# A change to a kernel

A Trainium2 kernel in raw Bass. Each change is traced through the code before it is run; then its result is given, and at the end why.

## The inputs

From the reference program:

~~~python
D_MODEL = 1024
BATCH = 1
SEQ = 1024
DEPTH = 1
N_MIXERS = 2
MLA_HEADS = 16
Q_LORA = 384
KV_LORA = 256
QK_NOPE = 64
QK_ROPE = 32
V_HEAD = 64
ROPE_THETA = 10000.0
Q_BLOCK = 128
MLA_IN = Q_LORA + KV_LORA + QK_ROPE
POOL_WINDOWS = (2, 4, 8, 16)
POOL_GROUPS = len(POOL_WINDOWS)
POOL_GROUP_DIM = D_MODEL // POOL_GROUPS
MOE_GROUPS = 4
EXPERTS_PER_GROUP = 8
N_EXPERTS = MOE_GROUPS * EXPERTS_PER_GROUP
MOE_TOP_K = 2
EXPERT_FF = D_MODEL // 4
DN_ALPHA = (2.0 * DEPTH) ** 0.25
DN_BETA = (8.0 * DEPTH) ** -0.25
LN_EPS = 1e-5
RMS_EPS = 1e-6
N_MLA_LAYERS = (DEPTH + N_MIXERS - 1) // N_MIXERS
N_POOL_LAYERS = DEPTH // N_MIXERS
kernel_name = 'hybrid_mla_pool_hmoe_deepnorm_adaln'
_drawn_inputs = setup_inputs
def setup_inputs(seed: int = 0) -> dict:
    key = jax.random.key(seed)
    ks = jax.random.split(key, 24)
    f32 = jnp.float32
    def nrm(k, shape, scale):
        return jax.random.normal(k, shape, f32) * scale
    offsets = jax.random.randint(ks[2], (BATCH, 1), 0, 1024, dtype=jnp.int32)
    positions = (offsets + jnp.arange(SEQ, dtype=jnp.int32)[None, :]).astype(jnp.int32)
    return {
        'x': nrm(ks[0], (BATCH, SEQ, D_MODEL), 1.0),
        'c': nrm(ks[1], (BATCH, D_MODEL), 1.0),
        'positions': positions,
        'w_mod': nrm(ks[3], (DEPTH, D_MODEL, 6 * D_MODEL), 0.5 * D_MODEL ** -0.5),
        'b_mod': nrm(ks[4], (DEPTH, 6 * D_MODEL), 0.01),
        'ln_g': 1.0 + nrm(ks[5], (DEPTH, 2, D_MODEL), 0.02),
        'ln_b': nrm(ks[6], (DEPTH, 2, D_MODEL), 0.01),
        'w_in': nrm(ks[7], (N_MLA_LAYERS, D_MODEL, MLA_IN), D_MODEL ** -0.5),
        'q_norm_g': 1.0 + nrm(ks[8], (N_MLA_LAYERS, Q_LORA), 0.02),
        'kv_norm_g': 1.0 + nrm(ks[9], (N_MLA_LAYERS, KV_LORA), 0.02),
        'w_uq': nrm(ks[10], (N_MLA_LAYERS, Q_LORA, MLA_HEADS * (QK_NOPE + QK_ROPE)), Q_LORA ** -0.5),
        'w_ukv': nrm(ks[11], (N_MLA_LAYERS, KV_LORA, MLA_HEADS * (QK_NOPE + V_HEAD)), KV_LORA ** -0.5),
        'w_o': nrm(ks[12], (N_MLA_LAYERS, MLA_HEADS * V_HEAD, D_MODEL), DN_BETA * (MLA_HEADS * V_HEAD) ** -0.5),
        'w_pool': nrm(ks[13], (N_POOL_LAYERS, POOL_GROUPS, POOL_GROUP_DIM, POOL_GROUP_DIM), DN_BETA * POOL_GROUP_DIM ** -0.5),
        'pool_scale': 1.0 + nrm(ks[14], (N_POOL_LAYERS, D_MODEL), 0.1),
        'w_group_router': nrm(ks[15], (DEPTH, D_MODEL, MOE_GROUPS), D_MODEL ** -0.5),
        'b_group_router': nrm(ks[16], (DEPTH, MOE_GROUPS), 0.01),
        'w_expert_router': nrm(ks[17], (DEPTH, D_MODEL, N_EXPERTS), D_MODEL ** -0.5),
        'b_expert_router': nrm(ks[18], (DEPTH, N_EXPERTS), 0.01),
        'w_gate': nrm(ks[19], (DEPTH, N_EXPERTS, D_MODEL, EXPERT_FF), D_MODEL ** -0.5),
        'w_up': nrm(ks[20], (DEPTH, N_EXPERTS, D_MODEL, EXPERT_FF), D_MODEL ** -0.5),
        'w_down': nrm(ks[21], (DEPTH, N_EXPERTS, EXPERT_FF, D_MODEL), DN_BETA * EXPERT_FF ** -0.5),
    }
def setup_inputs(seed=0):
    import zlib
    import numpy as np
    out = dict(_drawn_inputs(seed))
    spreads = {}
    factors = {'b_mod': 4.036,
     'ln_b': 3.02,
     'q_norm_g': 8.0,
     'kv_norm_g': 6.839,
     'b_group_router': 7.327,
     'b_expert_router': 5.462}
    for name, (base, spread) in spreads.items():
        noise = np.random.default_rng([zlib.crc32(name.encode()), seed]).standard_normal(out[name].shape)
        drawn = base * np.exp(spread * noise) if base else spread * noise
        out[name] = __import__('jax').numpy.asarray(drawn.astype(out[name].dtype))
    for name, factor in factors.items():
        out[name] = (out[name] * factor).astype(out[name].dtype)
    return out
~~~

## The kernel

This version passes the check below. Parts that the changes do not touch are left out, as marked.

~~~python
from contextlib import ExitStack
import numpy as np
import concourse.bass as bass
from concourse import mybir
F32, F32R, BF16, I32, U32 = mybir.dt.float32, mybir.dt.float32r, mybir.dt.bfloat16, mybir.dt.int32, mybir.dt.uint32
ALU = mybir.AluOpType
ACT = mybir.ActivationFunctionType
AX = mybir.AxisListType
P = 128
D = 1024
S = 1024
T = S // P
KD = D // P
H = 16
QL, KVL, NOPE, ROPE, VH = 384, 256, 64, 32, 64
HR = ROPE // 2
ZW = QL + KVL + ROPE
QH = NOPE + ROPE
KVH = NOPE + VH
G, EPG = 4, 8
E = G * EPG
FF = 256
TOPK = 2
TILES_MAX = E + TOPK * S // P
LOOP_TABLE = TILES_MAX + 4
# ... lines 26 to 35 left out
def build_trunk(nc, x, c, positions, w_mod, b_mod, ln_g, ln_b, w_in, q_norm_g, kv_norm_g, w_uq, w_ukv, w_o,
# ... lines 37 to 41 left out
    with ctx:
        def sb(name, shape, dt=F32):
            return ctx.enter_context(nc.sbuf_tensor(name, shape, dt))
        def sem(name):
            return ctx.enter_context(nc.semaphore(name))
        PS = ctx.enter_context(nc.psum_tensor("banks", [P, 8, 512], F32))
# ... lines 48 to 55 left out
        reg_x = region("reg_x", T * D)
# ... lines 57 to 59 left out
        reg_lat = region("reg_lat", 5 * D)
        reg_work = region("reg_work", 11264)
        reg_klo = region("reg_klo", 2 * S)
        x_tok = reg_x[:].rearrange("p (t d) -> p t d", t=T)
# ... lines 64 to 67 left out
        acc = reg_mod[:]
# ... lines 69 to 73 left out
        at = [0]
# ... lines 75 to 78 left out
        win_sb = work(KD * ZW).rearrange("p (k n) -> p k n", k=KD)
        MOD_BUFS = 4
        mod_w = [reg_up[:, i * 2 * D:(i + 1) * 2 * D] for i in range(MOD_BUFS)]
# ... lines 82 to 84 left out
        k_rot = work(T * ROPE).rearrange("p (t r) -> p t r", t=T)
        rope_k = work(4 * T * HR).rearrange("p (a t r) -> p a t r", a=4, t=T)
        at[0] = 0
        work(4 * S)
        kT_hi = [parts_at(f"kT_hi{i}", "reg_work", i * S, [P, S]) for i in range(2)]
# ... lines 90 to 96 left out
        probs = [work(S) for _ in range(2)]
        pT = [work(S).rearrange("p (b q) -> p b q", b=T) for _ in range(2)]
        at[0] = 0
        work(2 * D)
        oT_hi = [parts_at(f"oT_hi{i}", "reg_work", i * D, [P, KD, P]) for i in range(2)]
        oT_lo = [parts_at(f"oT_lo{i}", "reg_mod", i * D, [P, KD, P]) for i in range(2)]
        wo_hi = parts_at("wo_hi", "reg_up", 0, [P, KD, D])
        wo_lo = parts_at("wo_lo", "reg_x", 0, [P, KD, D])
        h2T = work(D).rearrange("p (k q) -> p k q", k=KD)
# ... lines 106 to 109 left out
        at[0] = 0
# ... lines 111 to 114 left out
        sil = [work(FF) for _ in range(2)]
# ... lines 116 to 127 stand in the diff
        wdn = [reg_mod[:, KD * 2 * FF:KD * 2 * FF + 2 * D].rearrange("p (k n) -> p k n", k=2),
               reg_up[:, KD * 2 * FF:KD * 2 * FF + 2 * D].rearrange("p (k n) -> p k n", k=2)]
        y_at = [reg_x[:, i * D:(i + 1) * D] for i in range(8)] + [reg_up[:, i * D:(i + 1) * D] for i in range(8)]
        ya, yb = y_at[0::2], y_at[1::2]
        ident = sb("ident", [P, P])
# ... lines 133 to 137 left out
        iota_row = sb("iota_row", [P, P])
        iota_tiles = sb("iota_tiles", [P, T])
        row_id = sb("row_id", [P, TOPK * T])
        freq = sb("freq", [P, HR])
        c_col = sb("c_col", [P, KD])
# ... lines 143 to 165 left out
        w_rt = sb("w_rt", [P, KD, G + E])
        b_rt = sb("b_rt", [P, G + E])
        logits = sb("logits", [P, T, G + E])
# ... lines 169 to 184 left out
        wts = sb("wts", [P, TOPK, T])
# ... lines 186 to 188 left out
        tile_end = sb("tile_end", [P, E])
# ... lines 190 to 193 left out
        slot_w = sb("slot_w", [P, LOOP_TABLE])
        past = sb("past", [P, LOOP_TABLE])
        slot_in = sb("slot_in", [P, TOPK, T])
        slot_dv = sb("slot_dv", [P, TOPK, T])
        idx_f = sb("idx_f", [P, LOOP_TABLE])
        idx_u = sb("idx_u", [P, LOOP_TABLE], U32)
# ... lines 200 to 213 stand in the diff
        c_ready = sem("c_ready")
        ld_win = sem("ld_win")
        ld_up = sem("ld_up")
# ... lines 217 to 222 left out
        z_out = sem("z_out")
# ... lines 224 to 228 left out
        znT_out = sem("znT_out")
        ang_done = sem("ang_done")
        trig_done = sem("trig_done")
        krot_done = sem("krot_done")
        krT_done = sem("krT_done")
        krT_out = sem("krT_out")
        krT_lo = sem("krT_lo")
# ... lines 236 to 238 left out
        oT_rest = sem("oT_rest")
# ... lines 240 to 253 left out
        ld_ln2 = sem("ld_ln2")
        ld_xs = [sem(f"ld_xs{i}") for i in range(2)]
        oT_done = sem("oT_done")
        oT_out = sem("oT_out")
        yo_done = sem("yo_done")
        yo_used = sem("yo_used")
# ... lines 260 to 265 left out
        h2T_out = sem("h2T_out")
        lg_done = sem("lg_done")
        lg_out = sem("lg_out")
        rt_exp_in = sem("rt_exp_in")
        rt_exp = sem("rt_exp")
        member_done = sem("member_done")
# ... lines 272 to 278 stand in the diff
        ld_gu = [sem(f"ld_gu{i}") for i in range(2)]
# ... lines 280 to 309 left out
        PROJ = 8
# ... lines 311 to 318 stand in the diff
            sp.dma_start(w_rt[:, :, 0:G], w_gr[0].rearrange("(k p) n -> p k n", p=P)).then_inc(ld_small, 16)
# ... lines 320 to 341 stand in the diff
            sp.dma_start(wuq_sb, w_uq[0].rearrange("(k p) n -> p k n", p=P)).then_inc(ld_up, 16)
            sp.dma_start(wukv_sb, w_ukv[0].rearrange("(k p) n -> p k n", p=P)).then_inc(ld_up, 16)
# ... lines 344 to 346 left out
            sp.dma_start(Ga, ln_g[0, 0:1, :].broadcast_to([P, D])).then_inc(ld_ln, 16)
            sp.dma_start(Ba, ln_b[0, 0:1, :].broadcast_to([P, D])).then_inc(ld_ln, 16)
            for t in range(T):
                if t >= 2:
                    sp.wait_ge(std_in, t - 1)
                sp.dma_start(xs[t % 2], x_t[:, t, :]).then_inc(ld_xs[t % 2], 16)
# ... lines 353 to 357 left out
            sp.wait_ge(tiles_known, 1)
# ... lines 359 to 367 left out
            def refill(i, b, both):
# ... lines 369 to 373 left out
                sp.wait_ge(ye_done, i * 2 + (b + 1))
# ... lines 375 to 384 stand in the diff
            with sp.Fori(0, rounds_less) as i:
                for b in range(2):
# ... lines 387 to 392 stand in the diff
                    sp.dma_start(dst[t], y_rows[a * S + t * P:a * S + (t + 1) * P, :]).then_inc(ld_y[t], 16)
# ... lines 394 to 398 left out
        def _(pe):
            def mm(o, a, b, start, stop):
                return nc.tensor.matmul(o, a, b, start=start, stop=stop, skip_group_check=True)
            pe.wait_ge(consts, 1)
            def xT_group(g):
                half, k = g // KD, g % KD
                pe.wait_ge(ld_x[half], 16)
# ... lines 406 to 413 left out
            pe.wait_ge(mod_done, KD)
# ... lines 415 to 419 left out
            pe.wait_ge(ld_win, 16)
            pe.wait_ge(xT_out, KD)
            def z_tile(t):
                b = 2 * (t % 2)
                if t >= 2:
                    pe.wait_ge(z_out, t - 1)
                for lo, hi in ((0, 512), (512, ZW)):
                    for k in range(KD):
                        ins = mm(PS[:, b + lo // 512, 0:hi - lo], hT[:, k, t * P:(t + 1) * P],
                                 win_sb[:, k, lo:hi], k == 0, k == KD - 1)
                ins.then_inc(z_done, 1)
            def zn_tile(t):
                pe.wait_ge(zn_done, t + 1)
                if t >= 1:
                    pe.wait_ge(znT_out, t)
                for j in range(5):
                    bank, off = (4, j) if j < 3 else (5, j - 3)
                    ins = nc.tensor.transpose(PS[:, bank, off * P:(off + 1) * P], zs[t % 2][:, j * P:(j + 1) * P], ident[:])
                ins.then_inc(znT_done, 1)
            z_tile(0)
# ... lines 440 to 456 stand in the diff
                return mm(o, a_lo, b_hi, False, stop)
# ... lines 458 to 463 stand in the diff
                    pe.wait_ge(proj_out, hn * PROJ + m)
                    if m == 0 or m > 4:
                        pe.wait_ge(lo_out, hn * 4 + max(m - 4, 0))
                half = m % 2
                if m < 2:
                    for t in range(4):
                        for k in range(3):
                            ins = mm(PS[:, bank, t * QH:(t + 1) * QH], qlatT[:, k, (half * 4 + t) * P:(half * 4 + t + 1) * P],
                                     wuq_sb[:, k, bass.ds(hn * QH, QH)], k == 0, k == 2)
                elif m < 4:
                    for t in range(4):
                        for k in range(2):
                            ins = mm(PS[:, bank, t * KVH:(t + 1) * KVH], kvlatT[:, k, (half * 4 + t) * P:(half * 4 + t + 1) * P],
                                     wukv_sb[:, k, bass.ds(hn * KVH, KVH)], k == 0, k == 1)
                elif m < 6:
                    pe.sem_inc(k_turn, 1)
                    for t in range(4):
                        ins = nc.tensor.transpose(PS[0:NOPE, bank, t * P:(t + 1) * P], k_h[:, half * 4 + t, :], ident[:])
                else:
                    if m == 6:
                        pe.wait_ge(q_rot, hn + 1)
                    for t in range(4):
                        ins = nc.tensor.transpose(PS[0:QH, bank, t * P:(t + 1) * P], q_h[:, half * 4 + t, :], ident[:])
                ins.then_inc(proj_done, 1)
# ... lines 488 to 521 left out
            def head(h, hp, first, nxt):
                for i in range(T):
# ... lines 524 to 530 left out
                    elif not first:
                        turn(h - 1, T - 1)
                    if i >= 2:
# ... lines 534 to 542 stand in the diff
                for q in range(2):
# ... lines 544 to 549 left out
            pe.wait_ge(mod_done, MOD_STEPS)
            def mod_row(m):
                sec, half = (2, 4, 3, 5)[m // 2], m % 2
# ... lines 553 to 559 left out
            def turn_o(t):
                for half in range(2):
                    if t >= 1:
                        pe.wait_ge(oT_rest, 2 * t - 1 + half)
                    for k in range(4):
# ... lines 565 to 607 stand in the diff
                for u in range(t + 1):
                    mm(PS[:, 0, t * E:(t + 1) * E], before_bf[:] if u == t else ones_bf[:], member[:, u, :], u == 0, u == t)
# ... lines 610 to 621 stand in the diff
                pe.wait_ge(gathered[b], i * 16 + 16)
                if not (isinstance(i, int) and i == 0 and b == 0):
# ... lines 624 to 662 left out
            turn_hidden(rounds, 1)
# ... lines 664 to 670 stand in the diff
                half, k = g // KD, g % KD
                act.wait_ge(xT_done, g + 1)
                nc.scalar.activation(hT[:, k, half * 512:(half + 1) * 512], PS[:, 4 + g % 4, :], ACT.Identity,
                                     bias=mod_cols[:, k:k + 1], scale=mod_cols[:, KD + k:KD + k + 1]).then_inc(xT_out, 1)
# ... lines 675 to 680 stand in the diff
                act.wait_ge(ms_done, 2 * t + 1)
# ... lines 682 to 686 left out
                for j in range(5):
                    src = PS[:, 4, j * P:(j + 1) * P] if j < 3 else PS[:, 5, (j - 3) * P:(j - 2) * P]
                    dst = qlatT[:, j, t * P:(t + 1) * P] if j < 3 else kvlatT[:, j - 3, t * P:(t + 1) * P]
# ... lines 690 to 702 stand in the diff
                ts = slice(half * 4, half * 4 + 4)
                if m < 2:
                    ins = nc.scalar.activation(q_h[:, ts, :], PS[:, bank, 0:4 * QH].rearrange("p (t d) -> p t d", t=4), ACT.Copy)
                elif m < 4:
                    src = PS[:, bank, :].rearrange("p (t d) -> p t d", t=4)
                    nc.scalar.activation(k_h[:, ts, :], src[:, :, 0:NOPE], ACT.Copy)
                    ins = nc.scalar.activation(v_h[hp][:, ts, :], src[:, :, NOPE:], ACT.Copy)
                elif m < 6:
                    ins = nc.scalar.activation(kT_hi[hp][0:NOPE, half * 512:(half + 1) * 512], PS[0:NOPE, bank, :], ACT.Copy)
                else:
                    ins = nc.scalar.activation(qT_hi[hp][0:QH, half * 512:(half + 1) * 512], PS[0:QH, bank, :], ACT.Copy, scale=SCALE)
                ins.then_inc(proj_out, 1)
# ... lines 715 to 722 left out
            def head(h, hp, nxt):
                for i in range(T):
# ... lines 725 to 727 left out
                    if nxt and i < 4:
                        copy_out(i, h + 1, 1 - hp)
                    if not nxt:
# ... lines 731 to 737 stand in the diff
                for q in range(2):
# ... lines 739 to 756 stand in the diff
                    act.wait_ge(h2T_done, 2 * t + half + 1)
# ... lines 758 to 764 stand in the diff
            act.wait_ge(table_done, 1)
            rounds = act.value_load(rounds_i[0:1, 0:1], min_val=T - 1, max_val=TILES_MAX // 2 - 1)
            def rows_out(i, b):
                act.wait_ge(xgT_done, i * 2 + (b + 1))
                nc.scalar.activation(xgT[b][:, 0:4, :], PS[:, 0, :].rearrange("p (k q) -> p k q", k=4), ACT.Copy).then_inc(xgT_outA, 1)
# ... lines 770 to 787 left out
        def _(dve):
            links = [0]
            def then(ins):
                links[0] += 1
# ... lines 792 to 803 stand in the diff
                dve.wait_ge(ld_mod[n % MOD_BUFS], 16 * (n // MOD_BUFS + 1))
                if n >= 1:
                    dve.wait_ge(mod_done, n)
                dve_.scalar_tensor_tensor(out=a, in0=mod_w[n % MOD_BUFS], scalar=c_act[:, k:k + 1], in1=a,
                                          op0=ALU.mult, op1=ALU.add).then_inc(mod_done, 1)
            for n in range(KD):
                mod_step(n)
# ... lines 811 to 819 stand in the diff
            then(dve_.tensor_scalar(turns[:], ang[:], float(1.0 / TWO_PI), ROUND, ALU.mult, ALU.add))
# ... lines 821 to 828 left out
            for t in range(T):
# ... lines 830 to 835 left out
                dve_.tensor_copy(zs[t % 2][:, 0:QL + KVL], z_flat[:, 0:QL + KVL]).then_inc(z_out, 1)
# ... lines 837 to 857 left out
            def rest(m, hn, hp):
                dve.wait_ge(proj_out, hn * PROJ + (m + 1))
                half, bank = m % 2, proj_bank(hn, m)
                cols = slice(half * 512, (half + 1) * 512)
# ... lines 862 to 893 left out
            for q in range(2):
                dve_.tensor_tensor(kT_lo[q][NOPE:QH, :], probs[0][NOPE:QH, :], kT_hi[q][NOPE:QH, :].bitcast(F32),
                                   ALU.subtract).then_inc(krT_lo, 1)
# ... lines 897 to 906 left out
            def oT_rests(t):
                for half in range(2):
                    ks = slice(half * 4, half * 4 + 4)
                    dve.wait_ge(oT_out, 2 * t + half + 1)
                    if t >= 2 and half == 0:
                        dve.wait_ge(yo_done, t - 1)
                    dve_.tensor_tensor(oT_lo[t % 2][:, ks, :], PS[:, half, :].rearrange("p (k q) -> p k q", k=4),
                                       oT_hi[t % 2][:, ks, :].bitcast(F32), ALU.subtract).then_inc(oT_rest, 1)
# ... lines 915 to 934 left out
            def normalise(t, r):
# ... lines 936 to 940 left out
# ... lines 941 to 947 stand in the diff
                then(dve_.max_index(g_idx[:, t, :], g_top[:, t, :], gl[:, t, :]))
                then(dve_.tensor_copy(g_idf[:, t:t + 1], g_idx[:, t, 0:1]))
                then(dve_.tensor_scalar(g_hot[:, t, :], iota_row[:, 0:G], g_idf[:, t:t + 1], None, ALU.is_equal))
                then(dve_.tensor_tensor(e_sel, logits[:, t, G:].rearrange("p (g e) -> p g e", g=G),
                                        g_hot[:, t, :].unsqueeze(2).broadcast_to([P, G, EPG]), ALU.mult))
                then(dve_.tensor_reduce(e_in[:, t, :], e_sel.rearrange("p g e -> p e g"), AX.X, ALU.add))
                then(dve_.max(e_top[:, t, :], e_in[:, t, :]))
                dve_.max_index(e_idx[:, t, :], e_top[:, t, :], e_in[:, t, :])
            then(dve_.memset(gl[:], -BIG))
            for t in range(T):
# ... lines 958 to 963 stand in the diff
# ... lines 964 to 966 left out
                dve_.tensor_tensor(r, y, g1p, ALU.mult).then_inc(yo_used, 1)
                dve.wait_ge(yo_used, t + 1)
                then(dve_.scalar_tensor_tensor(out=r, in0=xs[t % 2], scalar=ALPHA, in1=r, op0=ALU.mult, op1=ALU.add))
                normalise(t, r)
                if t >= 2:
                    dve.wait_ge(h2_stored[t % 2], 16 * (t // 2))
# ... lines 973 to 980 stand in the diff
            choose(T - 1)
# ... lines 982 to 1000 left out
            then(dve_.tensor_copy(count[:], PS[:, 1, 0:E]))
            then(dve_.tensor_tensor(over, count[:].unsqueeze(2).broadcast_to([P, E, T]),
# ... lines 1003 to 1017 stand in the diff
            for a in range(TOPK):
                then(dve_.tensor_tensor(picked[:, a], hot[:, a], place, ALU.mult))
            then(dve_.tensor_reduce(slot[:], picked, AX.X, ALU.add))
            then(dve_.tensor_scalar(slot_dv[:], slot[:], 1.0 / P, -0.5 + 0.5 / P, ALU.mult, ALU.add))
            then(dve_.tensor_scalar(slot_dv[:], slot_dv[:], ROUND, None, ALU.add))
# ... lines 1023 to 1042 stand in the diff
            then(dve_.tensor_copy(dst_u[:], row_f[:]))
# ... lines 1044 to 1049 stand in the diff
                dve.wait_ge(xgT_done, i * 2 + (b + 1))
# ... lines 1051 to 1057 left out
            def result_out(i, b):
                dve.wait_ge(ye_done, i * 2 + (b + 1))
                dve.wait_ge(y_free, i * 2 + (b + 1))
                dve_.scalar_tensor_tensor(out=y_e[b], in0=PS[:, 6:8, :].rearrange("p a n -> p (a n)"),
                                          scalar=slot_w[:, bass.ds(i * 2 + b, 1)], in1=g2p, op0=ALU.mult, op1=ALU.mult).then_inc(ye_out, 1)
            dve.sem_inc(ye_out, 1)
# ... lines 1064 to 1077 left out
            dve.wait_ge(ld_ln2, 32)
# ... lines 1079 to 1104 left out
        def _(pool):
            links = [0]
            def then(ins):
                links[0] += 1
                ins.then_inc(pol, 1)
                pool.wait_ge(pol, links[0])
# ... lines 1111 to 1151 left out
            for t in range(T):
                pool.wait_ge(h2_done, t + 1)
                pool.wait_ge(oT_done, 2 * t + 2)
# ... lines 1155 to 1167 left out
            def scatter(i, c, ahead):
# ... lines 1169 to 1174 left out
                if ahead:
                    pool.sem_inc(idx_seen, 1)
                    gather(1 - b)
                pool.wait_ge(ye_out, n + 2)
                pool.sem_inc(idx_seen, 1)
                g_.indirect_dma_start(y_rows, bass.IndirectOffsetOnAxis(dst_now[b][:, 0:1], 0), y_e[b], None,
                                      bounds_check=TOPK * S - 1, oob_is_err=False).then_inc(y_stored[b], 16)
                if c >= 1:
                    pool.wait_ge(y_stored[1 - b], i * 16 + 16)
                    pool.sem_inc(y_free, 1)
            pool.sem_inc(y_free, 2)
            g_.tensor_copy(idx_now[0][:], idx_u[:, 0:1])
            g_.tensor_copy(idx_now[1][:], idx_u[:, 1:2]).then_inc(idx_set, 1)
# ... lines 1188 to 1193 stand in the diff
            scatter(0, 0, True)
# ... lines 1195 to 1201 left out
            pool.sem_inc(y_all, 1)
            def add_bias(t):
                pool.wait_ge(scaled, t + 1)
                g_.tensor_tensor(yb[t], ya[t], lnb2, ALU.add).then_inc(out_done, 1)
            pool.wait_ge(ld_ln2, 32)
# ... lines 1207 to 1210 left out
                    add_bias(u)
# ... lines 1212 to 1218 stand in the diff
    return sum(1 if j < 4 else 2 for j in range(i)) if i >= 0 else -sum(1 if j % T < 4 else 2 for j in range(i, 0))
_INS = ["x", "c", "positions", "w_mod", "b_mod", "ln_g", "ln_b", "w_in", "q_norm_g", "kv_norm_g", "w_uq", "w_ukv", "w_o",
# ... lines 1221 to 1234 left out
~~~

## The check

Each version is built for the chip and then run in the instruction-level simulator with its race detector on. The run must end, and the outputs must be finite and agree with the reference within bounds. A version can fail by a data race, a semaphore race, a deadlock, NaN or inf, wrong values, a read of memory that it has not written, or a refusal by the build. The simulator fills memory that was never written with NaN and refuses most reads of bytes that still belong to an earlier tile.

## Change 1, to the kernel above

~~~diff
--- before.py
+++ after.py
@@ -116,12 +116,12 @@
         y_e = [work(D) for _ in range(2)]
         assert at[0] <= 9 * D
         lng2, lnb2 = reg_lat[:, 0:D], reg_lat[:, D:2 * D]
-        te_cmp = reg_lat[0:1, 2 * D:2 * D + LOOP_TABLE * E].rearrange("p (j e) -> p j e", e=E)
+        te_cmp = reg_lat[:, 2 * D:2 * D + E]
         place = reg_lat[:, 4 * D:4 * D + T * E].rearrange("p (t e) -> p t e", e=E)
         picked = reg_lat[:, 4 * D + T * E:4 * D + 3 * T * E].rearrange("p (a t e) -> p a t e", a=TOPK, e=E)
         hot = reg_x[:, 7 * D:7 * D + TOPK * T * E].rearrange("p (a t e) -> p a t e", a=TOPK, t=T)
         hot_in = reg_x[:, 0:TOPK * T * P].rearrange("p (a t j) -> p a t j", a=TOPK, t=T)
-        hot_dv = reg_x[:, 2 * D:2 * D + TOPK * T * 2 * TILES_MAX].rearrange("p (n a j) -> p n a j", n=TOPK * T, a=2)
+        hot_dv = reg_x[:, 2 * D:2 * D + TOPK * T * 2 * TILES_MAX].rearrange("p (a n j) -> p a n j", n=TOPK * T, a=2)
         over = reg_x[:, 7 * D + TOPK * T * E:7 * D + 3 * T * E].rearrange("p (e t) -> p e t", t=T)
         wgu = [reg_mod[:, 0:KD * 2 * FF].rearrange("p (k n) -> p k n", k=KD),
                reg_up[:, 0:KD * 2 * FF].rearrange("p (k n) -> p k n", k=KD)]
@@ -200,14 +200,15 @@
         dst_u = sb("dst_u", [P, LOOP_TABLE], U32)
         idx_now = [sb(f"idx_now{i}", [P, 1], U32) for i in range(2)]
         dst_now = [sb(f"dst_now{i}", [P, 1], U32) for i in range(2)]
-        te_f = sb("te_f", [1, LOOP_TABLE])
+        te_col = sb("te_col", [P, 1])
         te_i = sb("te_i", [1, LOOP_TABLE], I32)
         rounds_f = sb("rounds_f", [1, 2])
         rounds_i = sb("rounds_i", [1, 2], I32)
         consts = sem("consts")
         ld_x = [sem(f"ld_x{i}") for i in range(2)]
         ld_small = sem("ld_small")
-        ld_bmod = sem("ld_bmod")
+        ld_c = sem("ld_c")
+        ld_bmod = [sem(f"ld_bmod{i}") for i in range(2)]
         acc_zero = sem("acc_zero")
         ld_mod = [sem(f"ld_mod{i}") for i in range(MOD_BUFS)]
         mod_done = sem("mod_done")
@@ -272,7 +273,12 @@
         rank_done = sem("rank_done")
         rank_out = sem("rank_out")
         place_known = sem("place_known")
+        te_in = sem("te_in")
+        te_turned = sem("te_turned")
         hot_done = sem("hot_done")
+        hot_weighed = sem("hot_weighed")
+        w_acc = sem("w_acc")
+        rows_asked = sem("rows_asked")
         idx_acc = sem("idx_acc")
         tiles_known = sem("tiles_known")
         table_done = sem("table_done")
@@ -311,8 +317,27 @@
         POOL_ADDS = 2
         @block.sync
         def _(sp):
-            with nc.allow_non_contiguous_dma(reason="four vectors of at most 1024 elements"):
-                sp.dma_start(c_col[:], c.rearrange("o (k p) -> p (o k)", p=P)).then_inc(ld_small, 16)
+            with nc.allow_non_contiguous_dma(reason="a vector of 1024 elements"):
+                sp.dma_start(c_col[:], c.rearrange("o (k p) -> p (o k)", p=P)).then_inc(ld_c, 16)
+            x_t = x[0].rearrange("(t p) d -> p t d", p=P)
+            wm = w_mod[0].rearrange("(k p) n -> p k n", p=P)
+            def load_mod(n):
+                if n >= MOD_BUFS:
+                    sp.wait_ge(mod_done, n - MOD_BUFS + 1)
+                sec, k = n // KD, n % KD
+                sp.dma_start(mod_w[n % MOD_BUFS], wm[:, k, sec * 2 * D:(sec + 1) * 2 * D]).then_inc(ld_mod[n % MOD_BUFS], 16)
+            for n in range(2):
+                load_mod(n)
+            sp.wait_ge(acc_zero, 1)
+            sp.dma_start(acc[0:1, 0:2 * D], b_mod[:, 0:2 * D]).then_inc(ld_bmod[0], 16)
+            for n in range(2, KD):
+                load_mod(n)
+            sp.dma_start(x_tok[:, 0:4, :], x_t[:, 0:4, :]).then_inc(ld_x[0], 16)
+            sp.dma_start(win_sb, w_in[0].rearrange("(k p) n -> p k n", p=P)).then_inc(ld_win, 16)
+            sp.dma_start(x_tok[:, 4:8, :], x_t[:, 4:8, :]).then_inc(ld_x[1], 16)
+            sp.wait_ge(acc_zero, 2)
+            sp.dma_start(acc[0:1, 2 * D:], b_mod[:, 2 * D:]).then_inc(ld_bmod[1], 16)
+            with nc.allow_non_contiguous_dma(reason="three vectors of at most 1024 elements"):
                 sp.dma_start(qg_col[:], q_norm_g.rearrange("o (k p) -> p (o k)", p=P)).then_inc(ld_small, 16)
                 sp.dma_start(kvg_col[:], kv_norm_g.rearrange("o (k p) -> p (o k)", p=P)).then_inc(ld_small, 16)
                 sp.dma_start(pos_i[:], positions.rearrange("o (t p) -> p (o t)", p=P)).then_inc(ld_small, 16)
@@ -320,22 +345,6 @@
             sp.dma_start(w_rt[:, :, G:], w_er[0].rearrange("(k p) n -> p k n", p=P)).then_inc(ld_small, 16)
             sp.dma_start(b_rt[:, 0:G], b_gr.broadcast_to([P, G])).then_inc(ld_small, 16)
             sp.dma_start(b_rt[:, G:], b_er.broadcast_to([P, E])).then_inc(ld_small, 16)
-            x_t = x[0].rearrange("(t p) d -> p t d", p=P)
-            wm = w_mod[0].rearrange("(k p) n -> p k n", p=P)
-            def load_mod(n):
-                if n >= MOD_BUFS:
-                    sp.wait_ge(mod_done, n - MOD_BUFS + 1)
-                sec, k = n // KD, n % KD
-                sp.dma_start(mod_w[n % MOD_BUFS], wm[:, k, sec * 2 * D:(sec + 1) * 2 * D]).then_inc(ld_mod[n % MOD_BUFS], 16)
-            for n in range(MOD_BUFS):
-                load_mod(n)
-            sp.wait_ge(acc_zero, 1)
-            sp.dma_start(acc[0:1, :], b_mod).then_inc(ld_bmod, 16)
-            for half in range(2):
-                sp.dma_start(x_tok[:, half * 4:half * 4 + 4, :], x_t[:, half * 4:half * 4 + 4, :]).then_inc(ld_x[half], 16)
-            for n in range(MOD_BUFS, KD):
-                load_mod(n)
-            sp.dma_start(win_sb, w_in[0].rearrange("(k p) n -> p k n", p=P)).then_inc(ld_win, 16)
             for n in range(KD, MOD_STEPS):
                 load_mod(n)
             sp.wait_ge(mod_done, MOD_STEPS)
@@ -375,10 +384,10 @@
                 load_down(e_down, b)
             for b in range(2):
                 e_b = expert(b)
+                if b == 1:
+                    sp.wait_ge(rows_asked, 1)
                 load_gate_up(e_b, b)
                 load_down(e_b, b)
-            sp.dma_start(lng2, ln_g[0, 1:2, :].broadcast_to([P, D])).then_inc(ld_ln2, 16)
-            sp.dma_start(lnb2, ln_b[0, 1:2, :].broadcast_to([P, D])).then_inc(ld_ln2, 16)
             e_2 = expert(2)
             sp.wait_ge(hid_done, 1)
             load_gate_up(e_2, 0)
@@ -387,6 +396,8 @@
                     refill(i, b, True)
             refill(rounds_less, 0, True)
             refill(rounds_less, 1, False)
+            sp.dma_start(lng2, ln_g[0, 1:2, :].broadcast_to([P, D])).then_inc(ld_ln2, 16)
+            sp.dma_start(lnb2, ln_b[0, 1:2, :].broadcast_to([P, D])).then_inc(ld_ln2, 16)
             sp.wait_ge(y_all, 1)
             for t in range(T):
                 for a, dst in ((0, ya), (1, yb)):
@@ -440,17 +451,9 @@
             for g in range(KD, 2 * KD):
                 xT_group(g)
             pe.wait_ge(xT_out, 2 * KD)
-            for t in range(T):
-                if t + 1 < T:
-                    z_tile(t + 1)
+            for t in range(T - 1):
+                z_tile(t + 1)
                 zn_tile(t)
-            pe.wait_ge(krot_done, 1)
-            for half in range(2):
-                for t in range(4):
-                    ins = nc.tensor.transpose(PS[0:ROPE, 6 + half, t * P:(t + 1) * P], k_rot[:, half * 4 + t, :], ident[:])
-            ins.then_inc(krT_done, 1)
-            pe.wait_ge(ld_up, 32)
-            pe.wait_ge(znT_out, T)
             def mm_parts(o, a_hi, a_lo, b_hi, b_lo, start, stop):
                 mm(o, a_hi, b_hi, start, False)
                 mm(o, a_hi, b_lo, False, False)
@@ -458,6 +461,10 @@
             def project(m, hn, hp):
                 bank = proj_bank(hn, m)
                 if isinstance(hn, int) and hn == 0:
+                    if m < 2:
+                        pe.wait_ge(znT_out, 4 + 4 * m)
+                    if m == 2:
+                        pe.wait_ge(z_out, T)
                     if m >= 4:
                         pe.wait_ge(proj_out, m - 1 if m < 6 else m - 3)
                 else:
@@ -534,9 +541,17 @@
                         values(h, hp, i - 2)
                     elif not first:
                         values(h - 1, 1 - hp, T - 2 + i)
-            pe.wait_ge(krT_out, 1)
-            pe.wait_ge(krT_lo, 2)
-            for m in range(PROJ):
+            pe.wait_ge(ld_up, 32)
+            project(0, 0, 0)
+            zn_tile(T - 1)
+            for m in range(1, 4):
+                project(m, 0, 0)
+            pe.wait_ge(krot_done, 1)
+            for half in range(2):
+                for t in range(4):
+                    ins = nc.tensor.transpose(PS[0:ROPE, half, t * P:(t + 1) * P], k_rot[:, half * 4 + t, :], ident[:])
+            ins.then_inc(krT_done, 1)
+            for m in range(4, PROJ):
                 project(m, 0, 0)
             head(0, 0, True, True)
             with pe.Fori(0, (H - 2) // 2) as hh:
@@ -565,43 +580,48 @@
                         ins = nc.tensor.transpose(PS[:, half, k * P:(k + 1) * P],
                                                   o_tok[:, t, (half * 4 + k) * P:(half * 4 + k + 1) * P], ident[:])
                     ins.then_inc(oT_done, 1)
-            def out_proj(t):
-                pe.wait_ge(oT_rest, 2 * t + 2)
-                if t >= 2:
-                    pe.wait_ge(yo_used, t - 1)
-                for half in range(2):
-                    cols = slice(half * 512, (half + 1) * 512)
-                    for k in range(KD):
-                        ins = mm_parts(PS[:, 2 + 2 * (t % 2) + half, :], oT_hi[t % 2][:, k, :], oT_lo[t % 2][:, k, :],
-                                       wo_hi[:, k, cols], wo_lo[:, k, cols], k == 0, k == KD - 1)
-                ins.then_inc(yo_done, 1)
-            def route(t):
+            def out_proj(t, half):
+                if half == 0:
+                    pe.wait_ge(oT_rest, 2 * t + 2)
+                    if t >= 2:
+                        pe.wait_ge(yo_used, t - 1)
+                cols = slice(half * 512, (half + 1) * 512)
+                for k in range(KD):
+                    ins = mm_parts(PS[:, 2 + 2 * (t % 2) + half, :], oT_hi[t % 2][:, k, :], oT_lo[t % 2][:, k, :],
+                                   wo_hi[:, k, cols], wo_lo[:, k, cols], k == 0, k == KD - 1)
+                if half == 1:
+                    ins.then_inc(yo_done, 1)
+            def turn_h2(t):
                 pe.wait_ge(h2_done, t + 1)
                 for half in range(2):
-                    if t >= 1 or half == 1:
-                        pe.wait_ge(h2T_out, 2 * t + half)
-                    else:
+                    if t == 0 and half == 0:
                         pe.wait_ge(bc_out, 8)
+                    elif t >= 1:
+                        pe.wait_ge(lg_out if half == 0 else h2T_out, t if half == 0 else 2 * t)
                     for k in range(4):
-                        ins = nc.tensor.transpose(PS[:, 6, k * P:(k + 1) * P],
+                        ins = nc.tensor.transpose(PS[:, 6 + half, k * P:(k + 1) * P],
                                                   h2[t % 2][:, (half * 4 + k) * P:(half * 4 + k + 1) * P], ident[:])
                     ins.then_inc(h2T_done, 1)
+            def route(t):
                 pe.wait_ge(h2T_out, 2 * t + 2)
-                if t >= 1:
-                    pe.wait_ge(lg_out, t)
                 for k in range(KD):
-                    ins = mm(PS[:, 7, 0:G + E], h2T[:, k, :], w_rt[:, k, :], k == 0, k == KD - 1)
+                    ins = mm(PS[:, 6, 0:G + E], h2T[:, k, :], w_rt[:, k, :], k == 0, k == KD - 1)
                 ins.then_inc(lg_done, 1)
             turn_o(0)
             for t in range(T):
                 if t + 1 < T:
                     turn_o(t + 1)
-                out_proj(t)
+                out_proj(t, 0)
+                if t >= 2:
+                    route(t - 2)
+                out_proj(t, 1)
                 if t == 0:
                     for m in range(2, 8):
                         mod_row(m)
                 else:
-                    route(t - 1)
+                    turn_h2(t - 1)
+            route(T - 2)
+            turn_h2(T - 1)
             route(T - 1)
             pe.wait_ge(member_done, 1)
             for t in range(T):
@@ -610,12 +630,17 @@
             for u in range(T):
                 ins = mm(PS[:, 1, 0:E], ones_bf[:], member[:, u, :], u == 0, u == T - 1)
             ins.then_inc(rank_done, 1)
+            pe.wait_ge(te_in, 1)
+            mm(PS[0:1, 5, 0:P], te_col[:], ident[:], True, True).then_inc(te_turned, 1)
             for n in range(TOPK * T):
                 if n % 4 == 0:
                     pe.wait_ge(hot_done, n // 4 + 1)
-                ins = mm(PS[:, 2, 0:2 * TILES_MAX], hot_in[:, n // T, n % T, :], hot_dv[:, n].rearrange("p a j -> p (a j)"),
-                         n == 0, n == TOPK * T - 1)
+                ins = mm(PS[:, 2, 0:TILES_MAX], hot_in[:, n // T, n % T, :], hot_dv[:, 0, n, :], n == 0, n == TOPK * T - 1)
             ins.then_inc(idx_acc, 1)
+            pe.wait_ge(hot_weighed, 1)
+            for n in range(TOPK * T):
+                ins = mm(PS[:, 3, 0:TILES_MAX], hot_in[:, n // T, n % T, :], hot_dv[:, 1, n, :], n == 0, n == TOPK * T - 1)
+            ins.then_inc(w_acc, 1)
             pe.wait_ge(table_done, 1)
             rounds = pe.value_load(rounds_i[0:1, 0:1], min_val=T - 1, max_val=TILES_MAX // 2 - 1)
             def turn_rows(i, b):
@@ -664,7 +689,7 @@
             down(rounds, 1)
         @block.scalar
         def _(act):
-            act.wait_ge(ld_small, 16 * 8)
+            act.wait_ge(ld_c, 16)
             nc.scalar.activation(c_act[:], c_col[:], ACT.Silu).then_inc(c_ready, 1)
             act.wait_ge(cols_out, 1)
             for g in range(16):
@@ -675,6 +700,7 @@
             act.wait_ge(ang_done, 1)
             nc.scalar.activation(sin_t[:], ang[:], ACT.Sin)
             nc.scalar.activation(cos_t[:], turns[:], ACT.Sin).then_inc(trig_done, 1)
+            act.wait_ge(ld_small, 16 * 7)
             for t in range(T):
                 act.wait_ge(z_out, t + 1)
                 nc.scalar.activation(sq_junk, zs[t % 2][:, 0:QL], ACT.Square, scale=QL ** -0.5, accum_out=ms[:, t, 0:1]).then_inc(ms_done, 1)
@@ -690,13 +716,6 @@
                     gw = qg_col[:, j:j + 1] if j < 3 else kvg_col[:, j - 3:j - 2]
                     ins = nc.scalar.activation(dst, src, ACT.Copy, scale=gw)
                 ins.then_inc(znT_out, 1)
-            act.wait_ge(krT_done, 1)
-            for q in (1, 0):
-                for half in range(2):
-                    nc.scalar.activation(kT_hi[q][NOPE:QH, half * 512:(half + 1) * 512], PS[0:ROPE, 6 + half, :], ACT.Copy)
-                    if q == 0:
-                        ins = nc.scalar.activation(probs[0][NOPE:QH, half * 512:(half + 1) * 512], PS[0:ROPE, 6 + half, :], ACT.Copy)
-            ins.then_inc(krT_out, 1)
             def copy_out(m, hn, hp):
                 act.wait_ge(proj_done, hn * PROJ + (m + 1))
                 half, bank = m % 2, proj_bank(hn, m)
@@ -731,7 +750,16 @@
                         if i == 0:
                             act.wait_ge(ld_wo, 16)
                         nc.scalar.activation(wo_hi[:, i, :], wo_sb[:, i, :], ACT.Copy).then_inc(wo_split, 1)
-            for m in range(PROJ):
+            for m in range(4):
+                copy_out(m, 0, 0)
+            act.wait_ge(krT_done, 1)
+            for q in (1, 0):
+                for half in range(2):
+                    nc.scalar.activation(kT_hi[q][NOPE:QH, half * 512:(half + 1) * 512], PS[0:ROPE, half, :], ACT.Copy)
+                    if q == 0:
+                        ins = nc.scalar.activation(probs[0][NOPE:QH, half * 512:(half + 1) * 512], PS[0:ROPE, half, :], ACT.Copy)
+            ins.then_inc(krT_out, 1)
+            for m in range(4, PROJ):
                 copy_out(m, 0, 0)
             head(0, 0, True)
             with act.Fori(0, (H - 2) // 2) as hh:
@@ -739,18 +767,14 @@
                     head(hh * 2 + (1 + q), 1 - q, True)
             head(H - 1, 1, False)
             act.wait_ge(o_done, H * T)
-            for t in range(T):
-                def oT_copy(t):
-                    if t >= 2:
-                        act.wait_ge(yo_done, t - 1)
-                    for half in range(2):
-                        act.wait_ge(oT_done, 2 * t + half + 1)
-                        nc.scalar.activation(oT_hi[t % 2][:, half * 4:half * 4 + 4, :],
-                                             PS[:, half, :].rearrange("p (k q) -> p k q", k=4), ACT.Copy).then_inc(oT_out, 1)
-                if t == 0:
-                    oT_copy(0)
-                if t + 1 < T:
-                    oT_copy(t + 1)
+            def oT_copy(t):
+                if t >= 2:
+                    act.wait_ge(yo_done, t - 1)
+                for half in range(2):
+                    act.wait_ge(oT_done, 2 * t + half + 1)
+                    nc.scalar.activation(oT_hi[t % 2][:, half * 4:half * 4 + 4, :],
+                                         PS[:, half, :].rearrange("p (k q) -> p k q", k=4), ACT.Copy).then_inc(oT_out, 1)
+            def h2T_copy(t):
                 act.wait_ge(std_in, t + 1)
                 nc.scalar.activation(std[:, t:t + 1], mv[:, t, 1:2], ACT.Sqrt, bias=eps_ln[:]).then_inc(std_done, 1)
                 for half in range(2):
@@ -758,7 +782,14 @@
                     if half == 0 and t >= 1:
                         act.wait_ge(lg_done, t)
                     nc.scalar.activation(h2T[:, half * 4:half * 4 + 4, :],
-                                         PS[:, 6, :].rearrange("p (k q) -> p k q", k=4), ACT.Copy).then_inc(h2T_out, 1)
+                                         PS[:, 6 + half, :].rearrange("p (k q) -> p k q", k=4), ACT.Copy).then_inc(h2T_out, 1)
+            oT_copy(0)
+            for t in range(T):
+                if t + 1 < T:
+                    oT_copy(t + 1)
+                if t >= 1:
+                    h2T_copy(t - 1)
+            h2T_copy(T - 1)
             act.wait_ge(rt_exp_in, 1)
             nc.scalar.activation(g_exp[:], g_exp[:], ACT.Exp)
             nc.scalar.activation(e_exp[:], e_dif[:], ACT.Exp).then_inc(rt_exp, 1)
@@ -792,12 +823,13 @@
                 ins.then_inc(vec, 1)
                 dve.wait_ge(vec, links[0])
             dve_ = nc.vector
-            dve_.memset(acc, 0.0).then_inc(acc_zero, 1)
+            dve_.memset(acc[:, 0:2 * D], 0.0).then_inc(acc_zero, 1)
+            dve_.memset(acc[:, 2 * D:], 0.0).then_inc(acc_zero, 1)
             dve_.memset(eps_rms[:], RMS_EPS)
             then(dve_.memset(eps_ln[:], LN_EPS))
             dve.wait_ge(c_ready, 1)
-            dve.wait_ge(ld_bmod, 16)
-            dve.wait_ge(acc_zero, 1)
+            dve.wait_ge(ld_bmod[0], 16)
+            dve.wait_ge(acc_zero, 2)
             def mod_step(n):
                 sec, k = n // KD, n % KD
                 a = acc[:, sec * 2 * D:(sec + 1) * 2 * D]
@@ -811,9 +843,11 @@
             dve.wait_ge(cols_done, 1)
             dve_.tensor_copy(mod_cols[:, 0:KD], PS[:, 0, 0:KD])
             dve_.tensor_scalar(mod_cols[:, KD:], PS[:, 0, KD:2 * KD], 1.0, None, ALU.add).then_inc(cols_out, 1)
+            dve.wait_ge(ld_bmod[1], 16)
             for n in range(KD, KD + 6):
                 mod_step(n)
             dve.wait_ge(consts, 1)
+            dve.wait_ge(ld_small, 16 * 7)
             then(dve_.tensor_copy(pos_f[:], pos_i[:]))
             then(dve_.tensor_tensor(ang[:], pos_f[:].unsqueeze(2).broadcast_to([P, T, HR]),
                                     freq[:].unsqueeze(1).broadcast_to([P, T, HR]), ALU.mult))
@@ -941,7 +975,7 @@
                 then(dve_.tensor_scalar(r, r, mv[:, t, 0:1], rstd[:, t:t + 1], ALU.subtract, ALU.mult))
             def choose(t):
                 dve.wait_ge(lg_done, t + 1)
-                dve_.tensor_tensor(logits[:, t, :], PS[:, 7, 0:G + E], b_rt[:], ALU.add).then_inc(lg_out, 1)
+                dve_.tensor_tensor(logits[:, t, :], PS[:, 6, 0:G + E], b_rt[:], ALU.add).then_inc(lg_out, 1)
                 dve.wait_ge(lg_out, t + 1)
                 then(dve_.tensor_copy(gl[:, t, 0:G], logits[:, t, 0:G]))
                 then(dve_.max(g_top[:, t, :], gl[:, t, :]))
@@ -958,6 +992,8 @@
                 r = r_buf[t % 2]
                 if t + 1 < T:
                     oT_rests(t + 1)
+                if t >= 2:
+                    choose(t - 2)
                 dve.wait_ge(yo_done, t + 1)
                 b = 2 + 2 * (t % 2)
                 y = PS[:, b:b + 2, :].rearrange("p a n -> p (a n)")
@@ -973,8 +1009,7 @@
                     dve.wait_ge(h2T_done, 2 * (t - 1))
                 then(dve_.tensor_tensor(h2[t % 2], r, A2, ALU.mult))
                 dve_.tensor_tensor(h2[t % 2], h2[t % 2], B2, ALU.add).then_inc(h2_done, 1)
-                if t >= 1:
-                    choose(t - 1)
+            choose(T - 2)
             for b in range(2):
                 ins = dve_.memset(xg[b], 0.0)
             then(ins)
@@ -1003,15 +1038,15 @@
                                     iota_tiles[:].unsqueeze(1).broadcast_to([P, E, T]), ALU.is_gt))
             then(dve_.tensor_reduce(n_tiles[:], over, AX.X, ALU.add))
             then(dve_.tensor_tensor_scan(tile_end[:], ones[:, 0:E], n_tiles[:], 0.0, ALU.mult, ALU.add))
-            then(dve_.tensor_tensor(te_cmp, iota_row[0:1, 0:LOOP_TABLE].unsqueeze(2).broadcast_to([1, LOOP_TABLE, E]),
-                                    tile_end[0:1, :].unsqueeze(1).broadcast_to([1, LOOP_TABLE, E]), ALU.is_ge))
-            then(dve_.tensor_reduce(te_f[:], te_cmp, AX.X, ALU.add))
-            then(dve_.tensor_scalar(te_f[:], te_f[:], float(E - 1), None, ALU.min))
-            then(dve_.tensor_copy(te_i[:], te_f[:]))
+            then(dve_.tensor_scalar(te_cmp, tile_end[:], row_id[:, 0:1], None, ALU.is_lt))
+            then(dve_.tensor_reduce(te_col[:], te_cmp, AX.X, ALU.add))
+            dve_.tensor_scalar(te_col[:], te_col[:], float(E - 1), None, ALU.min).then_inc(te_in, 1)
             then(dve_.tensor_scalar(rounds_f[:, 0:1], tile_end[0:1, E - 1:E], 0.5, 0.25, ALU.mult, ALU.add))
             then(dve_.tensor_scalar(rounds_f[:, 0:1], rounds_f[:, 0:1], ROUND, -ROUND - 1.0, ALU.add, ALU.add))
             then(dve_.tensor_scalar(rounds_f[:, 1:2], rounds_f[:, 0:1], -1.0, None, ALU.add))
-            dve_.tensor_copy(rounds_i[:], rounds_f[:]).then_inc(tiles_known, 1)
+            dve_.tensor_copy(rounds_i[:], rounds_f[:])
+            dve.wait_ge(te_turned, 1)
+            dve_.tensor_copy(te_i[:], PS[0:1, 5, 0:LOOP_TABLE]).then_inc(tiles_known, 1)
             then(dve_.tensor_tensor(base[:], tile_end[:], n_tiles[:], ALU.subtract))
             then(dve_.scalar_tensor_tensor(out=place, in0=base[:].unsqueeze(1).broadcast_to([P, T, E]), scalar=float(P),
                                            in1=PS[:, 0, 0:T * E].rearrange("p (t e) -> p t e", t=T), op0=ALU.mult, op1=ALU.add))
@@ -1023,20 +1058,20 @@
             then(dve_.tensor_scalar(slot_dv[:], slot_dv[:], -ROUND, None, ALU.add))
             dve_.scalar_tensor_tensor(out=slot_in[:], in0=slot_dv[:], scalar=-float(P), in1=slot[:], op0=ALU.mult,
                                       op1=ALU.add).then_inc(place_known, 1)
-            then(dve_.tensor_tensor(hot_dv[:, :, 1, :], iota_row[:, 0:TILES_MAX].unsqueeze(1).broadcast_to([P, TOPK * T, TILES_MAX]),
+            then(dve_.tensor_tensor(hot_dv[:, 1], iota_row[:, 0:TILES_MAX].unsqueeze(1).broadcast_to([P, TOPK * T, TILES_MAX]),
                                     slot_dv[:].rearrange("p a t -> p (a t)").unsqueeze(2).broadcast_to([P, TOPK * T, TILES_MAX]),
                                     ALU.is_equal))
-            then(dve_.tensor_tensor(hot_dv[:, :, 0, :], hot_dv[:, :, 1, :],
-                                    row_id[:].unsqueeze(2).broadcast_to([P, TOPK * T, TILES_MAX]), ALU.mult))
-            dve_.tensor_tensor(hot_dv[:, :, 1, :], hot_dv[:, :, 1, :],
-                               wts[:].rearrange("p a t -> p (a t)").unsqueeze(2).broadcast_to([P, TOPK * T, TILES_MAX]), ALU.mult)
+            dve_.tensor_tensor(hot_dv[:, 0], hot_dv[:, 1],
+                               row_id[:].unsqueeze(2).broadcast_to([P, TOPK * T, TILES_MAX]), ALU.mult)
             dve.wait_ge(place_known, 1)
             for n in range(0, TOPK * T, 4):
                 a, ts = n // T, slice(n % T, n % T + 4)
                 dve_.tensor_tensor(hot_in[:, a, ts, :], iota_row[:].unsqueeze(1).broadcast_to([P, 4, P]),
                                    slot_in[:, a, ts].unsqueeze(2).broadcast_to([P, 4, P]), ALU.is_equal).then_inc(hot_done, 1)
+            dve_.tensor_tensor(hot_dv[:, 1], hot_dv[:, 1],
+                               wts[:].rearrange("p a t -> p (a t)").unsqueeze(2).broadcast_to([P, TOPK * T, TILES_MAX]),
+                               ALU.mult).then_inc(hot_weighed, 1)
             dve.wait_ge(idx_acc, 1)
-            dve_.tensor_copy(slot_w[:, 0:TILES_MAX], PS[:, 2, TILES_MAX:2 * TILES_MAX])
             then(dve_.tensor_copy(idx_f[:, 0:TILES_MAX], PS[:, 2, 0:TILES_MAX]))
             then(dve_.tensor_scalar(pad[:], idx_f[:], 0.0, 4.0 * S, ALU.is_equal, ALU.mult))
             then(dve_.scalar_tensor_tensor(out=row_f[:], in0=idx_f[:], scalar=-1.0, in1=pad[:], op0=ALU.add, op1=ALU.add))
@@ -1044,6 +1079,8 @@
             then(dve_.tensor_scalar(past[:], row_f[:], float(S) - 0.5, -float(S), ALU.is_gt, ALU.mult))
             then(dve_.tensor_tensor(row_f[:], row_f[:], past[:], ALU.add))
             dve_.tensor_copy(idx_u[:], row_f[:]).then_inc(table_done, 1)
+            dve.wait_ge(w_acc, 1)
+            then(dve_.tensor_copy(slot_w[:, 0:TILES_MAX], PS[:, 3, 0:TILES_MAX]))
             dve.wait_ge(table_done, 1)
             rounds = dve.value_load(rounds_i[0:1, 0:1], min_val=T - 1, max_val=TILES_MAX // 2 - 1)
             def rows_out(i, b):
@@ -1188,6 +1225,7 @@
             pool.wait_ge(idx_set, 1)
             gather(0)
             gather(1)
+            pool.sem_inc(rows_asked, 1)
             pool.wait_ge(xgT_done, 1)
             then(g_.tensor_copy(idx_now[0][:], idx_u[:, 2:3]))
             gather(0)
@@ -1212,7 +1250,7 @@
             for u in range(T - 2, T):
                 add_bias(u)
 def proj_bank(h, m):
-    return (6, 7, 4, 5)[m % 4] if isinstance(h, int) and h == 0 else 6
+    return (6, 7, 2, 3)[m % 4] if isinstance(h, int) and h == 0 else 6
 def score_start(i):
     return P if i == 4 else 0
 def group_at(i):
~~~

### Trace

1. Hunks in order.
 - Layout: `te_cmp` becomes [P,E] at `reg_lat` 2D; `hot_dv` is laid out plane-major.
 - Allocation: `te_col` replaces `te_f`; `ld_c` and two `ld_bmod` are added; `te_in`, `te_turned`, `hot_weighed`, `w_acc`, `rows_asked` are new.
 - SP: c, modulation, bias halves, x and small loads are reordered; the second gate/up load waits for `rows_asked`; `ld_ln2` loads come after the rounds.
 - PE: krT moves after head 0's projections 0 to 3, into banks 0 and 1; head 0 uses banks 6, 7, 2, 3; `out_proj` is split by half; `turn_h2` and `route` are separated; te and w matmuls use banks 5 and 3.
 - ACT: waits, krT copies and h2T copies move. DVE: zeroing is split, `choose` is delayed, the table chain changes. Pool: one `sem_inc`.

2. Do the load counts still fit? c has `ld_c` 16. The small group is qg, kvg, pos, two `w_rt`, two `b_rt`: seven, so 112 = 16*7. DVE waits for it before `pos_i` and later `b_rt`. ACT waits before `qg_col`. PE reads `w_rt` long after `znT_out`, which follows ACT's wait. Ordered.

3. Can the bias DMA meet the zeroing? Columns 0:2D are sent at `acc_zero` 1, and 2D: at 2. Both increments come from one in-order DVE. Step 0 waits `ld_bmod[0]` and `acc_zero` 2; step 8 waits `ld_bmod[1]`. SP's load 4 waits `mod_done` 1, load 7 waits 4, and load 8 waits 5; none of these needs a later SP load.

4. Early projections. `z_tile(7)` wrote banks 2 and 3 and `z_tile(6)` banks 0 and 1. Project 2 waits `z_out` 8 before bank 2; krT follows on PE, so banks 0 and 1 are free. Project 0 uses bank 6 after `xT_out` 16, and its tokens 0 to 3 need `znT_out` 4. Project 1 needs 8, which `zn_tile(7)` supplies first. `zn_tile(7)` uses banks 4 and 5 after `znT_out` 7.

5. Reuse in head 0: m=4 takes bank 6 after `proj_out` 3, m=5 takes bank 7 after 4, m=6 bank 2 after 3, m=7 bank 3 after 4. Each covers the previous ACT reader, and 3 and 4 also cover the `k_h` halves.

6. Could this order deadlock? ACT copies m=0..3, then waits krT; PE issues krT after project 3. DVE waits krT before its remaining work, and `q_rot` is needed only at project 6. No cycle. `ld_up` now precedes `zn_tile(7)`; it needs `mod_done` complete. The placement of the last DVE modulation steps is in left-out lines; no printed wait ties them to `zn_tile(7)`.

7. The waits `krT_out` 1 and `krT_lo` 2 are gone from PE. ACT's krT copies precede its copy_out(4), so `proj_out` from m=4 covers them. DVE's krT_lo subtractions stand ahead of its head 0 low parts, so `lo_out` covers them. Head's own waits are left out, as is whether `q_h`, `k_h`, `v_h` share bytes with `k_rot` or `rope_k`, which krot_done used to protect before copy_out(0). This stays a residual risk.

8. The token loop, t=1. DVE's normalise(0) needs std(0), now issued after `oT_copy(2)`. That needs `yo_done` 1 and PE's turn_o(2), which needs `oT_rest` 3 and 4, made by DVE's `oT_rests(1)` before normalise(0). PE also passes mod rows 2..7; the DVE lines between normalise(0) and `h2_done` are printed and contain no bank copy, so those copies cannot be held behind it there.

9. Middle, t=4. PE: turn_o(5), out_proj half 0, route(2), half 1, turn_h2(3). route(2) waits `h2T_out` 6, from ACT's h2T_copy(2) in its trip 3. turn_h2(3) half 0 waits `lg_out` 3, from choose(2) on DVE's trip 4 after `oT_rests(5)`; choose(2) needs `lg_done` 3, given by route(2) before. `oT_rests(5)` needs ACT's oT_copy(5), which waits `yo_done` 4. ACT's h2T_copy(3) waits `lg_done` 3. All forward.

10. End of the loop: route(6), turn_h2(7) with `lg_out` 7 from choose(6), then route(7). DVE calls choose(5) at t=7, choose(6) after, choose(7) later. Bank 6 holds half 0 then the logits; route waits `h2T_out` 2t+2 before overwriting. Bank 7's next write waits `h2T_out` 2t. For `h2[t % 2]`, `h2T_done` 2(t-1) covers tile t-2. No bank is shared unguarded.

11. Expert table. `row_id` column 0 acts as p+1, since the index table subtracts 1 and treats 0 as padding; `tile_end < p+1` equals `p >= tile_end` for integers. The reduction and min give `te_col`. The matmul gives out[0,j] = sum_p te_col[p]*ident[p,j] = te_col[j], an exact small integer. LOOP_TABLE is 32+16+4 = 52, under 128. Bank 5 last held out_proj(7), read by DVE before `te_in`. The int copy waits `te_turned`. PE waits `te_in` right after `rank_done`: no cycle.

12. Is `te_cmp` on all partitions harmful? E columns at 2D; partition 0 there was already overwritten to 2D+1664, so a live broadcast row cannot lie there.

13. `hot_dv`: 2*16*48 = 1536 columns from 2D, clear of `hot_in` ending at 2048. Plane 0 is made from unweighed plane 1, and `hot_done` comes from later DVE instructions. Plane 1 is weighed after that; the idx matmuls read only plane 0. The w matmuls wait `hot_weighed`, and write bank 3 while DVE reads bank 2. Different banks.

14. DVE now reads bank 3 after `table_done`, when PE may be in the rounds. PE itself cannot enter them before issuing the w matmuls. turn_rows feeds bank 0 to ACT; the other half goes through DVE's `rows_out`, which follows the `slot_w` copy and its `vec` wait. A gate/up matmul into bank 3 that waits for DVE's half is ordered; the waits in the left-out lines decide whether any starts on ACT's half alone. `slot_w` is read only by DVE.

15. Late PE reads of `hot_in` against gathers: `xg` is zeroed before `hot_in` is built and separate from it by use. Weight loads go to `reg_mod` and `reg_up`. `rows_asked` comes after two gathers which need nothing that SP sends after its wait, so SP is not caught. `ld_ln2` is still issued before `y_all`, and its waits stand after the rounds.

16. No printed line gives a certain fault. The riskiest new access is the DVE read of bank 3 after `table_done`, closed on the printed lines by DVE order before `rows_out`; next is early copy_out into `reg_work`. The forecast is a pass, with those two as the remaining doubt.

Verdict before the run: it passes the check (chance of passing: 73 in 100).

### Result

The version passed the check.

## Why change 1 passed

A near version deadlocked:

~~~text
DeadlockException: Deadlock detected!
simulate(): machine quiescent with 37 timeline(s) still parked — deadlock:
  core 0 I-144: parked on SemWait { wait: SyncWait { sync_type: semaphore, id: 163, ant_name: Some("h2_done"), wait_mode: sem_ge_imm, wait_value: Some(3), wait_reg: None }, receive_overhead_ns: 0 }
  core 0 I-2086: parked on SemWait { wait: SyncWait { sync_type: semaphore, id: 169, ant_name: Some("lg_out"), wait_mode: sem_ge_imm, wait_value: Some(1), wait_reg: None }, receive_overhead_ns: 29 }
~~~

From that version to this one:

~~~diff
--- before.py
+++ after.py
@@ -768,16 +768,12 @@
             head(H - 1, 1, False)
             act.wait_ge(o_done, H * T)
-            for t in range(T):
-                def oT_copy(t):
-                    if t >= 2:
-                        act.wait_ge(yo_done, t - 1)
-                    for half in range(2):
-                        act.wait_ge(oT_done, 2 * t + half + 1)
-                        nc.scalar.activation(oT_hi[t % 2][:, half * 4:half * 4 + 4, :],
-                                             PS[:, half, :].rearrange("p (k q) -> p k q", k=4), ACT.Copy).then_inc(oT_out, 1)
-                if t == 0:
-                    oT_copy(0)
-                if t + 1 < T:
-                    oT_copy(t + 1)
+            def oT_copy(t):
+                if t >= 2:
+                    act.wait_ge(yo_done, t - 1)
+                for half in range(2):
+                    act.wait_ge(oT_done, 2 * t + half + 1)
+                    nc.scalar.activation(oT_hi[t % 2][:, half * 4:half * 4 + 4, :],
+                                         PS[:, half, :].rearrange("p (k q) -> p k q", k=4), ACT.Copy).then_inc(oT_out, 1)
+            def h2T_copy(t):
                 act.wait_ge(std_in, t + 1)
                 nc.scalar.activation(std[:, t:t + 1], mv[:, t, 1:2], ACT.Sqrt, bias=eps_ln[:]).then_inc(std_done, 1)
@@ -788,4 +784,11 @@
                     nc.scalar.activation(h2T[:, half * 4:half * 4 + 4, :],
                                          PS[:, 6 + half, :].rearrange("p (k q) -> p k q", k=4), ACT.Copy).then_inc(h2T_out, 1)
+            oT_copy(0)
+            for t in range(T):
+                if t + 1 < T:
+                    oT_copy(t + 1)
+                if t >= 1:
+                    h2T_copy(t - 1)
+            h2T_copy(T - 1)
             act.wait_ge(rt_exp_in, 1)
             nc.scalar.activation(g_exp[:], g_exp[:], ACT.Exp)
~~~

The easiest break is the token loop, where the stages of one tile now run at different lags: the h2 transpose and its copy one trip late, `route` and `choose` two. `turn_h2(1)` on PE waits `lg_out` 1. That comes from `choose(0)`, which DVE reaches in trip 2 only after `oT_rests(3)`. `oT_rests(3)` waits `oT_out` 7 and 8, made by `oT_copy(3)` on ACT.

In the passing version ACT's trip 2 issues `oT_copy(t + 1)` first and then `h2T_copy(t - 1)`, that is `oT_copy(3)` before `h2T_copy(1)`. `oT_copy(3)` itself needs only `yo_done` 2 and `oT_done` 7 and 8, all given before `turn_h2(1)`.

The near version kept the h2T work of tile t in trip t. Its trip 1 ran `oT_copy(2)` and then waited for `h2T_done` 3, which `turn_h2(1)` gives; `oT_copy(3)` stood behind that wait. The cycle is ACT, PE, DVE, ACT. The message fits: the `lg_out` wait at 1 (I-2086) is likely `turn_h2(1)` on PE, and `h2_done` 3 (I-144) is likely SP waiting for tile 2, a victim. The ACT and DVE members are traced, not named in the lines shown.

The deciding rule comes from the code: in-order waits on each queue must leave every producer ahead of the wait that needs it.

The trace in hindsight. The forecast was right. Step 9 decided it: for t=4 it linked `route(2)`, `choose(2)`, `oT_rests(5)` and `oT_copy(5)` and found every link forward. It did not spell out that `oT_copy(5)` stands before `h2T_copy(3)` on ACT, which is the line order the near run turns on. Step 8 supplied that order for `oT_copy(2)` and std(0). Steps 6, 7, 8 and 14 rested partly on left-out lines: modulation placement, work-region overlap, the row copies and the body of `normalise`, and the bank 3 waits. The pass settles the doubts of steps 7 and 14 for the simulator; on a chip they are not run. Step 16 ranked bank 3 above the token loop, where the near version failed.

To carry over. When a software-pipelined loop delays one engine's stage by a trip, walk the cycle of waits across all engines for the first trips and check that each in-order queue issues the next tile's feeding copy before it waits on the delayed stage.
